# A change to a kernel

A Trainium2 kernel in raw Bass. Each change is traced through the code before it is run; then its result is given, and at the end why.

## The inputs

From the reference program:

~~~python
D_MODEL = 1024
BATCH = 1
SEQ = 256
DEPTH = 2
CHUNK = 64
D_CONV = D_MODEL // 4
CONV_WIDTH = 31
SB_HEAD_DIM = 64
D_SB = D_MODEL // 2
N_SB_HEADS = D_SB // SB_HEAD_DIM
RET_HEAD_DIM = 64
D_RET = D_MODEL // 4
N_RET_HEADS = D_RET // RET_HEAD_DIM
D_MIX = D_CONV + D_SB + D_RET
D_IN_PROJ = 2 * D_CONV + 3 * D_SB + 4 * D_RET
D_FF = ((8 * D_MODEL // 3 + 127) // 128) * 128
Q_BLOCK = 128
ROPE_BASE = 10000.0
EPS = 1e-6
GRID_W = 64
CTX_LEN = 256
N_HEADS = 8
Q_LORA = 384
KV_LORA = 256
QK_NOPE = 64
QK_ROPE = 32
V_HEAD = 64
ATTN_SCALE = (QK_NOPE + QK_ROPE) ** -0.5
HY_WIDTH = 512
HY_EMB = 17
HY_FILTER_HIDDEN = 64
HY_DECAY_MIN = -math.log(1e-2) / 1.5
HY_DECAY_MAX = -math.log(1e-2) / 0.3
D_FF_2 = 2816
N_EXPERTS = 8
TOP_K = 2
N_DENSE = (DEPTH + 1) // 2
N_MOE = DEPTH // 2
KV_START = Q_LORA
HY_START = KV_START + KV_LORA + QK_ROPE
GATE_START = HY_START + 3 * HY_WIDTH
IN_COLS = GATE_START + 2 * D_MODEL
_drawn_inputs = setup_inputs
def setup_inputs(seed=0):
    out = dict(first_inputs(seed))
    for name, value in second_inputs(seed + 1).items():
        if name != "x":
            out[name + "_2"] = value
    return out
def setup_inputs(seed=0):
    import zlib
    import numpy as np
    out = dict(_drawn_inputs(seed))
    spreads = {}
    factors = {'ffn1_norm': 2.791,
     'conv_ln_g': 4.416,
     'conv_ln_b': 5.982,
     'ret_norm_g': 5.092,
     'ffn2_norm': 4.08,
     'ctx_2': 3.856,
     'norm1_g_2': 3.638,
     'norm2_g_2': 4.852,
     'q_norm_g_2': 8.0,
     'kv_norm_g_2': 8.0,
     'w_uk_2': 2.801,
     'hy_short_b_2': 4.221,
     'hy_b1_2': 8.0,
     'hy_b2_2': 5.566,
     'hy_freq_2': 8.0,
     'hy_decay_2': 4.145,
     'final_g_2': 2.843}
    for name, (base, spread) in spreads.items():
        noise = np.random.default_rng([zlib.crc32(name.encode()), seed]).standard_normal(out[name].shape)
        drawn = base * np.exp(spread * noise) if base else spread * noise
        out[name] = __import__('jax').numpy.asarray(drawn.astype(out[name].dtype))
    for name, factor in factors.items():
        out[name] = (out[name] * factor).astype(out[name].dtype)
    return out
~~~

## The kernel

This version passes the check below. Parts that the changes do not touch are left out, as marked.

~~~python
from contextlib import ExitStack
import math
import concourse.bass as bass
from concourse import mybir
import numpy as np
F32 = mybir.dt.float32
F32R = mybir.dt.float32r
ALU = mybir.AluOpType
ACT = mybir.ActivationFunctionType
AX = mybir.AxisListType
T = 256
D = 1024
# ... lines 13 to 23 left out
WARM = 18
# ... lines 25 to 82 left out
def program(nc, A, out):
    with ExitStack() as ctx:
# ... lines 85 to 126 left out
        ones = sb("ones", [128, 128])
# ... lines 128 to 168 left out
        W = ctx.enter_context(nc.psum_tensor("W", [128, 4, 512], F32))
# ... lines 170 to 196 left out
        proj_out, conv_step = sem("proj_out"), sem("conv_step")
# ... lines 198 to 291 left out
        OUTS = 22
        TAPS = 2 * CONV_W
        PHASES1 = (("ffn1", FFU), ("in", IN1), ("out", KT), ("ffn2", FFU))
        MERGE = [("gate_a", j) for j in range(KT)] + [("gate_h", j) for j in range(4)]
# ... lines 296 to 299 left out
        NM = len(MERGE)
        GATES = [n for n, (kind, j) in enumerate(MERGE) if kind in ("gate_a", "gate_h")]
        BRANCHES = [n for n in range(NM) if n not in GATES]
# ... lines 303 to 311 left out
        for inst, l, full in MIXES:
# ... lines 313 to 318 left out
            phases += [(inst + "merge", NM), (inst + "out", KT)] if full else []
# ... lines 320 to 438 left out
        def _(sp):
# ... lines 440 to 497 left out
        def _(pool):
# ... lines 499 to 567 left out
                    pool.dma_start(S[:, 0:2816], A["k_dft"]).then_inc(table_in, 16)
                    if inst == "x0":
                        for c in range(2):
                            src = C[:, 4 * c:4 * c + 4, :]
                            nc.gpsimd.tensor_tensor(G[:, c * 1024:(c + 1) * 1024].rearrange("p (k t) -> p k t", k=4), src, src,
                                                    ALU.mult).then_inc(side_squares, 4)
                        fold(G[:, :], side_squares, KT * SIDE["x0"] + KT, side_folded)
                    pool.wait_ge(dve_to_pool, heard.next("dve_to_pool"))
                    pool.wait_ge(kept_out, 16 * l + 16)
                    pool.dma_start(S[:, 2816:5376], kept[l]).then_inc(kept_in, 16)
            pool.wait_ge(weight_used, start["x1out"] + 1)
            nc.gpsimd.tensor_tensor(diagonal[:, :, :], ident[:, :].unsqueeze(1).broadcast_to([128, KT, 128]),
                                    MOD[:, 1, 40:48, 0:1].broadcast_to([128, KT, 128]), ALU.mult).then_inc(gate_diagonal, 1)
            pool.dma_start(gain_row, A["final_g_2"].partition_broadcast(128)).then_inc(gain_in, 16)
            pool.wait_ge(tok_out, 2)
            pool.dma_start(tokens_kept.rearrange("(a p) d -> p a d", p=128), TOK[:, :, :]).then_inc(kept_out, 16)
            pool.wait_ge(kept_out, 48)
            pool.wait_ge(plan_ready, 1)
            n_items = pool.value_load(plan[0:1, 40:41], min_val=1, max_val=ITEMS)
            with pool.Fori(0, n_items) as i:
                pool.wait_ge(index_ready, 1 + i)
                nc.gpsimd.tensor_tensor(row_index[:, 1:2], row_index[:, 0:1], plan[:, 33:34], ALU.add)
                pool.drain()
                pool.indirect_dma_start(ROWS, None, tokens_kept, bass.IndirectOffsetOnAxis(ap=row_index[:, 1:2], axis=0)
                                        ).then_inc(rows_gathered, 16)
        @block.tensor
        def _(pe):
            heard = Heard("pe", hs)
            mm = nc.tensor.matmul
            def f32(o, a, b, start=True, stop=True):
                return mm(o, a, b, start=start, stop=stop, skip_group_check=True)
            def mm3(o, wh, wl, xh, xl, start, stop, swap=False):
                for i, (a, b) in enumerate(((wh, xh), (wh, xl), (wl, xh))):
                    if swap:
                        a, b = b, a
                    last = mm(o, a, b, start=start and i == 0, stop=stop and i == 2, skip_group_check=True)
                return last
            def linear(p, units, x, to, by_tile=None, off=0, free=None, ahead=None, drain=True):
                N = len(units)
                for n, (kt, nn) in enumerate(units):
                    if ahead is not None:
                        ahead(n)
                    pe.wait_ge(weight_split, p + n + 1)
                    if n >= 4:
                        pe.wait_ge(hs[to(n - 4) + "_to_pe"], heard.next(to(n - 4) + "_to_pe"))
                    elif free is not None:
                        free()
                    if nn == 512:
                        pe.wait_ge(hs[to(n - 3) + "_to_pe"], heard.next(to(n - 3) + "_to_pe"))
                    wh, wl = whi[:, (p + n) % SPLIT, :], wlo[:, (p + n) % RAW, :]
                    xh, xl = x(n)
                    b = (n + off) % 4
                    for a in range(2 if nn == 512 else 1):
                        for k in range(kt):
                            if by_tile is not None and n == 0:
                                by_tile(k)
                            w_h, w_l = wh[:, k * nn:(k + 1) * nn], wl[:, k * nn:(k + 1) * nn]
                            o, ts = (W[:, b + a, :], slice(a * 128, a * 128 + 128)) if nn == 512 else (W[0:nn, b, 0:T], slice(0, T))
                            last = mm3(o, w_h, w_l, xh[:, k, ts], xl[:, k, ts], k == 0, k == kt - 1, swap=nn == 512)
                    last.then_inc(weight_used, 1)
                for n in range(max(N - 4, 0), N) if drain else ():
                    if n != N - 4 or units[-1][1] != 512:
                        pe.wait_ge(hs[to(n) + "_to_pe"], heard.next(to(n) + "_to_pe"))
            def norm(kt=KT, squared=False, o=W[:, 0, 0:T]):
                for k in range(kt):
                    if not squared:
# ... lines 634 to 639 stand in the diff
            def ffn(name):
                p = start[name]
                both = lambda k: GB[:, :, k, :] if name == "ffc" else HB[:, k, :]
                high = Ghi if name == "ffc" else Hhi
                for n, (kind, f) in enumerate(FFN):
                    if name == "ffc" and n < 4:
                        pe.wait_ge(dve_to_pe, heard.next("dve_to_pe"))
                    pe.wait_ge(weight_split, p + n + 1)
                    wh, wl = whi[:, (p + n) % SPLIT, :], wlo[:, (p + n) % RAW, :]
                    if kind == "down":
                        pe.wait_ge(dve_to_pe, heard.next("dve_to_pe"))
                        for d in range(KT):
                            w = slice(d * 128, (d + 1) * 128)
                            last = mm3(ACC[:, d, :], wh[:, w], wl[:, w], hhi[:, f % 2, :], hlo[:, f % 2, :],
                                       f == 0 and d % 2 == 0, f == NF - 1)
                            if f == NF - 1 and d in (1, 3, 5):
                                last.then_inc(sum_ready, 1)
                    else:
                        m = 2 * f + (kind == "up")
                        o = W[:, m % 3, :]
                        if m >= 3:
                            pe.wait_ge(halves_taken, HALVES[name] + m - 2)
                        for k in range(KT):
                            if n == 0 and name in SIDE_INPUT:
                                pe.wait_ge(side_split, KT * (SIDE[name] - 1) + k + 1)
                            elif n == 0:
                                pe.wait_ge(dve_to_pe, heard.next("dve_to_pe"))
                            w = slice(k * 128, (k + 1) * 128)
                            mm(o, wh[:, w], both(k), start=k == 0, stop=False, skip_group_check=True)
                            last = mm(o[:, 0:T], wl[:, w], high[:, k, :], start=False, stop=k == KT - 1,
                                      skip_group_check=True)
                    last.then_inc(weight_used, 1)
                    if name in SIDE_INPUT and kind == "up":
                        e = SIDE[name]
                        if f == 9:
                            side_sum(e, W[:, 3, 0:T])
                        if f == 13:
                            pe.wait_ge(side_root, e + 1)
                    if name == ("ffn1", 0) and kind == "up":
                        first_step(f)
                    if name == ("ffn2", 1) and kind == "up" and f == 18:
                        pe.wait_ge(freq_taken, 10)
                        side_sum(SIDE[name], W[:, 3, 0:T])
                    if name in FILTERS:
                        step = (f + 2 if kind == "down" else f) - FILTERS[name][1]
                        if kind == ("down" if 4 <= step < 10 else "up") and 0 <= step < 17:
                            filter_step(FILTERS[name][0], step)
            def first_step(f):
                o = W[:, 3, :]
                if f == 0:
                    pe.wait_ge(vectors_in, 16 * N_VECTORS)
                    for t, n in ((1, 94), (2, 96), (3, 106), (4, 72)):
                        last = nc.tensor.transpose(o[:, t * 128 - 128:t * 128 - 128 + n], rows[0:n, t, :], ident[0:n, 0:n])
                    last.then_inc(vectors_turned, 1)
                if 2 <= f < 6:
                    pe.wait_ge(params_taken, 1)
                    if f > 2:
                        pe.wait_ge(c_copied, f - 2)
                    for k in (2 * f - 4, 2 * f - 3):
                        for a in range(2):
                            src = TOKENS + 2048 + a * D + k * 128
                            at = k % 2 * T + a * 128
                            last = nc.tensor.transpose(o[:, at:at + 128], S[:, src:src + 128], ident[:, :])
                    last.then_inc(c_turned, 1)
            def mix1(l):
                p, outs = start["in", l], OUTS * l
# ... lines 706 to 708 left out
                def column(n):
                    wh, wl = split(n)
                    if n >= 4:
                        pe.wait_ge(proj_out, outs + n - 3)
# ... lines 713 to 727 left out
                def scores(i):
                    pe.wait_ge(proj_out, outs + 8 + 4 * i)
# ... lines 730 to 740 left out
                                      skip_group_check=True)
                    last.then_inc(z_ready, 1)
                def sums(i):
                    pe.wait_ge(cum_in, 2 * l + i + 1)
                    pe.wait_ge(z_taken, 2 * l + 2)
                    if i == 1:
                        pe.wait_ge(rot_taken, l + 1)
                    for b in range(4):
                        h = 4 * i + b
                        f32(ACC4[:, b, 0:256], tri[:, :], SE[:, h, 0:256], True, False)
                        f32(ACC4[:, b, 128:256], ones[:, :], SE[:, h, 256:384], False, True)
                        last = f32(ACC4[:, b, 256:384], tri[:, :], SE[:, h, 256:384])
                    last.then_inc(cum_ready, 1)
                def values(i):
                    pe.wait_ge(w_ready, 2 * l + i + 1)
                    for h in (4 * i, 4 * i + 2):
                        for g in (h, h + 1):
                            f32(ACC[side(g), 2 * (h // 2), 0:256], V1[:, 0, g * 64:g * 64 + 64], SZ[:, g, 0:256], True, False)
                        for g in (h, h + 1):
                            last = f32(ACC[side(g), 2 * (h // 2), 128:256], V1[:, 1, g * 64:g * 64 + 64], SZ[:, g, 256:384],
                                       False, True)
                    last.then_inc(y_ready, 1)
                def rotated():
                    pe.wait_ge(proj_out, outs + 16)
                    pe.wait_ge(cum_taken, 2 * l + 1)
                    for j in range(4):
                        last = f32(ACC[:, j, :], perm64[:, :], QKR[:, j, :])
                    last.then_inc(rot_ready, 1)
                def ret_scores():
                    pe.wait_ge(cum_taken, 2 * l + 2)
                    pe.wait_ge(rot_done, l + 1)
                    heads = [(h, QKR[side(h), h // 2, :], QKR[side(h), 2 + h // 2, :]) for h in range(4)]
                    for h, q, k in heads:
                        f32(ACC4[:, h, 0:256], k[:, 0:128], q)
                    for h, q, k in heads:
                        last = f32(ACC4[:, h, 256:384], k[:, 128:256], q[:, 128:256])
                    last.then_inc(ret_ready, 1)
                def ret_values():
                    pe.wait_ge(ret_decayed, l + 1)
                    pe.wait_ge(proj_out, outs + 20)
                    for h in (0, 2):
                        at = h // 2 * T
                        for g in (h, h + 1):
                            f32(W[side(g), 2, at:at + T], VR[:, 0, g * 64:g * 64 + 64], DS[:, g, 0:256], True, False)
                        for g in (h, h + 1):
                            last = f32(W[side(g), 2, at + 128:at + T], VR[:, 1, g * 64:g * 64 + 64], DS[:, g, 256:384], False,
                                       True)
                    last.then_inc(ret_out, 1)
                def mean(o2, o, ret_in, conv_in):
                    f32(o2, blk[:, :], ret_in.rearrange("p a t -> p (a t)"))
                    for i in range(2):
                        last = f32(o, ones[:, :], conv_in[:, i, :], i == 0, i == 1)
                    return last
                for n in range(9):
                    column(n)
                scores(0)
                for n in range(9, 13):
                    column(n)
                scores(1)
                column(13)
                column(14)
                sums(0)
                column(15)
                pe.wait_ge(proj_out, outs + 14)
                rows(16, 4, 256, 0)
                rows(17, 4, 256, 4)
# ... lines 807 to 814 stand in the diff
                ret_values()
                rows(22, 2, 512, 4)
                pe.wait_ge(ret_y, l + 1)
                pe.wait_ge(conv_step, TAPS * (l + 1))
                mean(W[:, 3, :], ACC[:, 0, :], TT[:, 6:8, :], CY).then_inc(means, 1)
                rows(23, 2, 512, 6)
                pe.wait_ge(squares, l + 1)
                mean(W[:, 2, :], W[:, 3, 0:T], TT[:, 0:2, :], TT[:, 2:4, :]).then_inc(variances, 1)
                pe.wait_ge(proj_out, outs + 22)
# ... lines 824 to 829 stand in the diff
                    if n % 2 == 0:
                        pe.wait_ge(y_split if n < 4 else tail_split, 2 * l + n % 4 // 2 + 1)
                    for d in range(KT):
                        w = slice(d * 128, (d + 1) * 128)
                        last = mm3(YT[:, d, :], wh[:, w], wl[:, w], Ghi[:, k, :], Glo[:, k, :], n == 0 and d % 2 == 0,
                                   n == KT - 1)
                        if n == KT - 1 and d in (1, 3, 5):
                            last.then_inc(sum_ready, 1)
                    last.then_inc(weight_used, 1)
            def attention(keys, q):
                nk = keys // 128
                def nope(i, p):
                    if i:
                        pe.wait_ge(exp_out, 16 * q + 4 * i + 2 * p - 2)
                    for b in (2 * p, 2 * p + 1):
                        h = 4 * (i // 2) + b
                        f32(W[:, b, 0:keys], TT[side(h), h // 2, i % 2 * 128:i % 2 * 128 + 128], KN[side(h), h // 2, 0:keys],
                            True, False)
                def rope(i):
                    for b in range(4):
                        r = slice(32 * b, 32 * b + 32)
                        last = f32(W[:, b, 0:keys], TT[r, 4 + i // 2, i % 2 * 128:i % 2 * 128 + 128], KR[r, 0:keys], False, True)
                    last.then_inc(scores_out, 1)
                def turn(i, b):
                    pe.wait_ge(exp_out, 16 * q + 4 * i + b + 1)
                    if b >= 2:
                        pe.wait_ge(turned_first, 8 * q + 2 * i + b - 1)
                    elif i:
                        pe.wait_ge(turned_last, 8 * q + 2 * i + b - 1)
                    for a in range(nk):
                        w = slice(a * 128, (a + 1) * 128)
                        last = nc.tensor.transpose(bank(4 + b % 2)[:, w], P2[:, (4 * i + b) % 3, w], ident[:, :])
                    last.then_inc(turned, 1)
                def values(i, p):
                    o = bank(6 + i % 2)[:, p * 128:p * 128 + 128]
                    if p == 0 and i >= 2:
                        pe.wait_ge(o_taken, 4 * q + i - 1)
                    pe.wait_ge(turned_last if p else turned_first, 8 * q + 2 * i + 2)
                    for a in range(nk):
                        for b in (2 * p, 2 * p + 1):
                            h = 4 * (i // 2) + b
                            f32(o[side(h), :], V2[:, a, h * 64:h * 64 + 64], PT2[:, b, a * 128:(a + 1) * 128],
                                a == 0 and p == 0, a == nk - 1)
                def spread(i):
                    pe.wait_ge(sums_inverted, 4 * q + i + 1)
                    for b in range(4):
                        c = 16 + 4 * (i % 2) + b
                        last = f32(bank(6 + i % 2)[side(b), 256 + 128 * (b // 2):384 + 128 * (b // 2)],
                                   small[:, c:c + 1].broadcast_to([128, 64]), ident[:, :], False, True)
                    last.then_inc(values_out, 1)
                nope(0, 0)
                nope(0, 1)
                rope(0)
                for i in range(4):
                    turn(i, 0)
                    turn(i, 1)
                    if i < 3:
                        nope(i + 1, 0)
                    turn(i, 2)
                    turn(i, 3)
                    if i < 3:
                        nope(i + 1, 1)
                        rope(i + 1)
                    values(i, 0)
                    values(i, 1)
                    spread(i)
# ... lines 896 to 904 left out
            def filter_step(l, step):
# ... lines 906 to 910 left out
                    pe.wait_ge(sine_out, 2 * l + 1)
                    f32(o[0:64, 0:T], w2s, s_s).then_inc(sine_in, 1)
                elif 4 <= step < 8:
                    a, c = (step - 4) // 2, step % 2
                    pe.wait_ge(sine_out, 2 * l + 2)
                    pe.wait_ge(filter_in, 16 * NT * (l + 1))
                    pe.wait_ge(damped, 4 * l + step - 4)
                    f32(o, s_s[:, a * 128:(a + 1) * 128], w3[:, c * 512:(c + 1) * 512]).then_inc(raw_taps, 1)
                elif step == 9:
                    pe.wait_ge(magnitude, 2 * l + 2)
                    for c in range(4):
                        last = f32(o[:, c:c + 1], ENV[:, 0, 0, c * 128:(c + 1) * 128], ones[:, 0:1])
                    last.then_inc(tap_sums, 1)
                elif 11 <= step < 16:
                    f = step - 11
                    table = (fc, fc, fs0, fs0, fcn)[f]
                    pe.wait_ge(parts_ready, l + 1)
                    pe.wait_ge(freq_taken, 5 * l + f)
                    for a in range(2):
                        last = f32(o, table[:, a, f % 2 * 128:f % 2 * 128 + 128],
                                   HSUM[:, a, :] if f in (0, 1, 4) else HH[:, a, 0, :], a == 0, a == 1)
                    last.then_inc(freq_ready, 1)
            def taken(q, n):
                if n in GATES:
                    pe.wait_ge(gate_taken, 16 * q + GATES.index(n) + 1)
                else:
                    pe.wait_ge(branch_taken, 16 * q + BRANCHES.index(n) + 1)
            def merge(inst, first, last):
                p, q = start[inst + "merge"], FULL[inst]
                for n in range(first, last):
                    kind, j = MERGE[n]
                    pe.wait_ge(weight_split, p + n + 1)
                    if n >= 4:
                        taken(q, n - 4)
                    if inst == "x0" and n == 3:
                        pe.wait_ge(side_root, SIDE["x0"] + 1)
                    if (kind, j) == ("attn", 0):
                        pe.wait_ge(attn_split, q + 1)
                    if (kind, j) == ("hyena", 0):
                        pe.wait_ge(hyena_split, q + 1)
                    wh, wl = whi[:, (p + n) % SPLIT, :], wlo[:, (p + n) % RAW, :]
                    xh, xl = {"attn": (Ghi, Glo), "hyena": (Ghi[:, 4:8, :], Glo[:, 4:8, :])}.get(kind, (Hhi, Hlo))
                    kt = merge_size[n][0]
                    for k in range(kt):
                        w = slice(k * 128, (k + 1) * 128)
                        done = mm3(W[:, n % 4, 0:T], wh[:, w], wl[:, w], xh[:, k, :], xl[:, k, :], k == 0, k == kt - 1)
                    done.then_inc(weight_used, 1)
            def hyena(inst):
                nonlocal tables
                tables += 1
                merge(inst, 0, 2)
                pe.wait_ge(table_in, 16 * tables)
                pe.wait_ge(o_taken, 4 * FULL[inst] + 4)
                pe.wait_ge(act_to_pe, heard.next("act_to_pe"))
                for f in range(4):
                    for a in range(2):
                        last = f32(bank(4 + f), (fc, fsn)[f // 2][:, a, f % 2 * 128:f % 2 * 128 + 128], ZT[:, a, :],
                                   a == 0, a == 1)
                last.then_inc(pe_to_dve, 1)
                merge(inst, 2, 5)
                pe.wait_ge(dve_to_pe, heard.next("dve_to_pe"))
                for c in range(4):
                    for f in range(4):
                        last = f32(bank(4 + c)[:, 0:T], YF[:, f, c * 128:(c + 1) * 128], ginv[:, f, :], f == 0, f == 3)
                last.then_inc(pe_to_dve, 1)
            def mix2(inst):
# ... lines 977 to 982 stand in the diff
                        f32(ACC[:, 6, :], ones[:, :], TT[:, 0, :]).then_inc(pe_to_act, 1)
                    if inst == "x1" and n == 1:
                        pe.wait_ge(side_root, len(SIDE) + 1)
                    if inst == "x1" and n == 2:
                        pe.wait_ge(ctx_keys, 1)
                    if n != 8:
                        return
                    pe.wait_ge(lat_squares, q + 1)
                    for k in range(3):
                        f32(ACC[:, 4, :], ones[:, :], TT[:, k, :], k == 0, k == 2)
                    for k in range(2):
                        f32(ACC[:, 6, :], ones[:, :], TT[:, 3 + k, :], k == 0, k == 1)
                    for i in range(2 if x else 1):
                        last = f32(ACC[:, 2 + i, :], selk[:, i, :], PQ[:, 5, :])
                    last.then_inc(lat_stats, 1)
                linear(start[inst + "in"], IN2(True), lambda n: (Hhi, Hlo), to_in2(True),
                       by_tile=lambda k: pe.wait_ge(side_split, k + 1) if inst == "c0" else
                       pe.wait_ge(dve_to_pe, heard.next("dve_to_pe")),
                       ahead=latents, drain=False)
                free = lambda: pe.wait_ge(dve_to_pe, heard.next("dve_to_pe"))
                if inst == "x1":
                    linear(start["c1qkv"], QKV(False, False), lambda n: (Ghi[:, 5:7, :], Glo[:, 5:7, :]), lambda n: "act", off=2,
                           free=free, ahead=lambda n: pe.wait_ge(side_split, CTX_SIDE + 2) if n == 0 else None)
                nq = 8 if x else 6
                linear(start[inst + "qkv"], QKV(True, x), lambda n: (Ghi, Glo) if n < nq else (Ghi[:, 3:5, :], Glo[:, 3:5, :]),
                       lambda n: "dve" if x and n < 4 else "act", off=0 if inst == "x1" else 2,
                       free=None if inst == "x1" else free,
                       ahead=lambda n: pe.wait_ge(lat_split, 5 * q + (3 if x and n < 4 else 5)) if n in (0, 4) else None)
                pe.wait_ge(keys_ready, q + 1)
                attention(512 if x else 256, q)
# ... lines 1013 to 1018 stand in the diff
                linear(start["c1in"], IN2(False), lambda n: (Ghi, Glo), None,
                       by_tile=lambda k: pe.wait_ge(side_split, KT * SIDE["ffx"] + k + 1), drain=False)
                for k in range(KT):
                    if k == 0:
                        pe.wait_ge(ctx_in, 1)
                    pe.wait_ge(act_to_pe, heard.next("act_to_pe"))
                    last = f32(W[:, 0, 0:T], ones[:, :], TT[:, k, :], k == 0, k == KT - 1)
                last.then_inc(pe_to_act, 1)
                pe.wait_ge(side_squares, CTX_SIDE + 1)
# ... lines 1028 to 1033 stand in the diff
                        last = f32(GP[:, k, :], TOK[:, a, k * 128:(k + 1) * 128], sel[:, a, :].bitcast(F32), a == 0, a == 1)
                last.then_inc(pe_to_act, 1)
            def turn_gathered(i):
                pe.wait_ge(rows_gathered, 16 + 16 * i)
                for k in range(KT):
                    last = nc.tensor.transpose(GP[:, k, :], ROWS[:, k * 128:(k + 1) * 128], ident[:, :])
                last.then_inc(pe_to_act, 1)
            def scatter(a):
                for y in (Yhi, Ylo):
                    for c in range(2):
                        last = mm(ACC4[:, 2 + c, :], selT[:, a * 128:(a + 1) * 128], y[:, c * 512:(c + 1) * 512],
                                  start=y is Yhi, stop=y is Ylo, skip_group_check=True)
                last.then_inc(pe_to_dve, 1)
            def turn(g):
                pe.wait_ge(dve_to_pe, heard.next("dve_to_pe"))
                for j in range(GROUPS[g] // 128):
                    at = slice(j * 128, (j + 1) * 128)
                    last = nc.tensor.transpose(W[:, 2 * (g % 2), at], hdt[:, g % 2, at], ident[:, :])
                last.then_inc(pe_to_act, 1)
            def item(i):
                for n, (kind, g, j) in enumerate(ITEM):
                    parts = GROUPS[g] // 128
                    if kind == "down" and j == 0:
                        if g == NG - 1:
                            pe.wait_ge(dve_to_pe, heard.next("dve_to_pe"))
                        pe.wait_ge(dve_to_pe, heard.next("dve_to_pe"))
                    pe.wait_ge(weight_split, MOE + n + 1 + i * FFU)
                    wh, wl = whi[:, (MOE + n) % SPLIT, :], wlo[:, (MOE + n) % RAW, :]
                    if kind == "down":
                        at = slice(j * 128, (j + 1) * 128)
                        for c in range(2):
                            o = YP[:, c * 512:(c + 1) * 512]
                            w = slice(c * 512, (c + 1) * 512)
                            last = mm3(o, wh[:, w], wl[:, w], hgi[:, g % 2, at], hgo[:, g % 2, at], g == 0 and j == 0,
                                       g == NG - 1 and j == parts - 1, swap=True)
                    else:
                        o = W[:, 2 * (g % 2) + (kind == "up"), 0:GROUPS[g]]
                        kt = 1024 // GROUPS[g]
                        for k in range(kt):
                            w = slice(k * GROUPS[g], (k + 1) * GROUPS[g])
                            at = j * kt + k
                            last = mm3(o, wh[:, w], wl[:, w], Hhi[:, at, 0:128], Hlo[:, at, 0:128],
                                       at == 0, at == KT - 1, swap=True)
                    last.then_inc(weight_used, 1)
                    if kind == "gate" and j == parts - 1 and g >= 1:
                        if g == 1:
                            pe.wait_ge(dve_to_pe, heard.next("dve_to_pe"))
                            scatter(0)
                        turn(g - 1)
                        if g == 2:
                            pe.wait_ge(dve_to_pe, heard.next("dve_to_pe"))
                            scatter(1)
                        if g == 3:
                            pe.wait_ge(dve_to_pe, heard.next("dve_to_pe"))
                            for a in range(2):
                                nc.tensor.transpose(ACC[:, 4, a * 128:(a + 1) * 128], sel[:, a, :].bitcast(F32), ident[:, :])
                            for a in range(2):
                                last = f32(ACC[:, 6, 0:1], sel[:, a, :].bitcast(F32), now[:, 2 + a:3 + a], a == 0, a == 1)
                            last.then_inc(pe_to_act, 1)
                        if g == 4:
                            pe.wait_ge(dve_to_pe, heard.next("dve_to_pe"))
                            for a in range(2):
                                last = f32(ACC[:, 6, 0:1], sel[:, a, :].bitcast(F32), now[:, 6 + a:7 + a], a == 0, a == 1)
                            last.then_inc(pe_to_act, 1)
                    if kind == "up" and g == NG - 1 and j == parts - 1:
                        pe.wait_ge(act_to_pe, heard.next("act_to_pe"))
                        turn_gathered(i)
# ... lines 1101 to 1108 stand in the diff
                for k in (2 * b, 2 * b + 1):
                    for a in range(2):
                        src = TOKENS + a * D + k * 128
                        last = nc.tensor.transpose(ACC[:, k, a * 128:(a + 1) * 128], S[:, src:src + 128], ident[:, :])
                last.then_inc(x_turned, 1)
            for b in range(4):
                pe.wait_ge(x_squared, b + 1)
                for k in (2 * b, 2 * b + 1):
                    last = f32(W[:, 0, 0:T], ones[:, :], TT[:, k, :], k == 0, k == KT - 1)
# ... lines 1118 to 1132 stand in the diff
            mix2("x0")
            ffn("ffc")
            ffn("ffx")
            ctx_keys_values()
            mix2("x1")
            for k in range(KT):
                if k == 0 or k >= 5:
                    pe.wait_ge(act_to_pe, heard.next("act_to_pe"))
                last = f32(W[:, 0, 0:T], ones[:, :], TT[:, k, :], k == 0, k == KT - 1)
            last.then_inc(pe_to_act, 1)
            for a in range(2):
                for k in range(KT):
                    last = nc.tensor.transpose(ACC[:, 4 * a + k // 2, k % 2 * 128:k % 2 * 128 + 128],
                                               X[:, k, a * 128:(a + 1) * 128], ident[:, :])
                last.then_inc(rows_of_tokens, 1)
            for k in range(KT):
                pe.wait_ge(act_to_pe, heard.next("act_to_pe"))
                last = f32(W[0:NE, 3, 0:T], rt[:, k, :], TT[:, k, :], k == 0, k == KT - 1)
            last.then_inc(logits_turned, 1)
            def turn_tokens(a):
                pe.wait_ge(x_kept, a + 1)
                for k in range(KT):
                    last = nc.tensor.transpose(ACC[:, 4 * a + k // 2, k % 2 * 128:k % 2 * 128 + 128],
                                               TT[:, k, a * 128:(a + 1) * 128], ident[:, :])
                last.then_inc(rows_of_tokens, 1)
            turn_tokens(0)
            pe.wait_ge(logits_out, 1)
            for a in range(2):
                last = nc.tensor.transpose(W[:, 3, 256 + NE * a:256 + NE * a + NE], LT[:, a * 128:(a + 1) * 128],
                                           ident[0:NE, 0:NE])
            last.then_inc(logits_turned, 1)
            turn_tokens(1)
            pe.wait_ge(gate_diagonal, 1)
            for c in range(2):
                last = f32(W[:, 1 + c, :], ones[:, :], diagonal[:, 4 * c:4 * c + 4, :].rearrange("p k n -> p (k n)"))
            last.then_inc(gate_spread, 1)
            pe.wait_ge(routed, 1)
            taken = route[:, 4, 0:16].rearrange("p (a e) -> p a e", a=2)
            f32(W[:, 3, 0:8], mask[:, 0:128], taken[:, 0, :])
            f32(W[:, 3, 8:16], ones[:, :], taken[:, 0, :], True, False)
# ... lines 1173 to 1184 stand in the diff
            with pe.Fori(0, n_items) as i:
# ... lines 1186 to 1191 stand in the diff
                    for y in (Yhi, Ylo):
                        last = mm((ACC4[:, 2 + a, :], W[:, a, :])[c], selT[:, a * 128:(a + 1) * 128], y[:, c * 512:(c + 1) * 512],
                                  start=y is Yhi, stop=y is Ylo, skip_group_check=True)
                last.then_inc(scattered, 1)
        LEAD = 4
        @block.scalar
        def _(act):
            heard = Heard("act", hs)
            A_ = nc.scalar.activation
            def link(ins):
                ins.then_inc(act_done, 1)
                act.wait_ge(act_done, heard.next("act_done"))
            def tell(name):
                A_(small[0:1, 50:51], small[0:1, 51:52], ACT.Copy)
                act.drain().then_inc(hs[name], 1)
            done = [0]
            def upto(n, end=MOE):
                while done[0] < min(n, end):
                    g = done[0]
                    act.wait_ge(landed[g % RAW], 16 * (g // RAW + 1))
                    if g >= SPLIT:
                        act.wait_ge(weight_used, g - SPLIT + 1)
                    A_(whi[:, g % SPLIT, 0:LONG[g]], raw[:, g % RAW, 0:LONG[g]], ACT.Copy).then_inc(weight_high, 1)
                    done[0] += 1
            def linear(p, units, to, evac, off=0, extra=None, stop=MOE):
                for n in range(len(units)):
                    upto(min(p + n + 1 + LEAD, stop), stop)
                    if to(n) == "act":
                        act.wait_ge(weight_used, p + n + 1)
                        evac(n, (n + off) % 4).then_inc(act_to_pe, 1)
                    if extra is not None:
                        extra(n)
            def norm(src, kt=KT, shift=None, dst=None, at=0, after="one", ahead=None, behind=None, o=W[:, 0, 0:T]):
                if after == "one":
                    act.wait_ge(dve_to_act, heard.next("dve_to_act"))
                for k in range(kt if after != "squared" else 0):
                    if after == "tiles":
                        act.wait_ge(dve_to_act, heard.next("dve_to_act"))
                    A_(TT[:, k, :], src[:, k, :], ACT.Square).then_inc(act_to_pe, 1)
                if ahead is not None:
                    upto(ahead)
                act.wait_ge(pe_to_act, heard.next("pe_to_act"))
                A_(R[:, :], o, ACT.Sqrt, bias=epsc, scale=1.0 / (kt * 128)).then_inc(act_to_dve, 1)
                if behind is not None:
                    upto(behind)
                if dst is not None:
                    for k in range(kt):
                        act.wait_ge(dve_to_act, heard.next("dve_to_act"))
                        A_(dst[:, at + k, :], TT[:, k, :], ACT.Identity,
                           bias=zeroc if shift is None else shift(k)).then_inc(act_to_dve, 1)
            SIDES = ((C, 0, 1, 0, Hhi), (C, 24, 1, 0, Ghi), (X, 24, 0, 0, Hhi), (C, 0, 1, 1, Ghi))
            def side_high_part(e, k):
                src, shift, st, l, dst = SIDES[e]
                act.wait_ge(side_scaled, KT * e + k + 1)
                A_(dst[:, k, :], TT[:, k, :], ACT.Identity, bias=MOD[:, l, shift + k, st:st + 1]).then_inc(side_high, 1)
            def side_step(e, f):
                if 1 <= f < 9:
                    if f == 1:
                        act.wait_ge(side_split, KT * e)
                    A_(TT[:, f - 1, :], SIDES[e][0][:, f - 1, :], ACT.Square).then_inc(side_squares, 1)
                if f == 11:
                    act.wait_ge(side_sums, e + 1)
                    A_(R[:, :], W[:, 3, 0:T], ACT.Sqrt, bias=epsc, scale=1.0 / D).then_inc(side_root, 1)
                if 13 <= f < 17:
                    for k in (2 * f - 26, 2 * f - 25):
                        side_high_part(e, k)
# ... lines 1258 to 1301 left out
            def mix1(l):
# ... lines 1303 to 1330 left out
                for n in range(IN1):
# ... lines 1332 to 1339 left out
                    if n not in (16, 20, 21, 22):
                        act.wait_ge(weight_used, p + n + 1)
                        if n == 17:
                            A_(VR[:, :, :], W[:, 0:2, 0:T], ACT.Copy).then_inc(proj_out, 2)
                        elif n == 23:
                            A_(V1[:, :, :], W[:, 0:2, :], ACT.Copy).then_inc(proj_out, 2)
                        else:
                            evac(n).then_inc(proj_out, 1)
# ... lines 1348 to 1405 left out
            def hyena(inst):
# ... lines 1407 to 1413 left out
                for n in range(NM):
# ... lines 1415 to 1633 left out
        def _(dve):
# ... lines 1635 to 1813 left out
            def mix1(l):
# ... lines 1815 to 1841 left out
                for n in range(IN1):
                    upto(p + n + 1 + LEAD)
                    if n == 4:
                        dve.wait_ge(proj_out, OUTS * l + 4)
# ... lines 1846 to 1947 left out
            def hyena(inst, l):
# ... lines 1949 to 1988 left out
                for n in range(KT, NM):
# ... lines 1990 to 2172 left out
            V.memset(ones[:, :], 1.0)
# ... lines 2174 to 2380 left out
~~~

## The check

Each version is built for the chip and then run in the instruction-level simulator with its race detector on. The run must end, and the outputs must be finite and agree with the reference within bounds. A version can fail by a data race, a semaphore race, a deadlock, NaN or inf, wrong values, a read of memory that it has not written, or a refusal by the build. The simulator fills memory that was never written with NaN and refuses most reads of bytes that still belong to an earlier tile.

## Change 1, to the kernel above

~~~diff
--- before.py
+++ after.py
@@ -634,6 +634,9 @@
                         pe.wait_ge(act_to_pe, heard.next("act_to_pe"))
                     last = f32(o, ones[:, :], TT[:, k, :], k == 0, k == kt - 1)
                 last.then_inc(pe_to_act, 1)
+            def keep_busy(n, o):
+                for _ in range(n):
+                    f32(o, ones[:, :], ones[:, :])
             def side_sum(e, o):
                 pe.wait_ge(side_folded, e + 1)
                 f32(o, ones[:, :], G[:, 0:T] if e == SIDE["x0"] else TT[:, 0, :]).then_inc(side_sums, 1)
@@ -807,8 +810,9 @@
                 rotated()
                 column(18)
                 column(19)
+                pe.wait_ge(proj_out, outs + 18)
+                keep_busy(13, W[:, 0, 0:128])
                 sums(1)
-                pe.wait_ge(proj_out, outs + 18)
                 rows(20, 2, 512, 0)
                 ret_scores()
                 rows(21, 2, 512, 2)
@@ -824,6 +828,8 @@
                 values(0)
                 values(1)
                 p = start["out", l]
+                pe.wait_ge(proj_out, outs + 24)
+                keep_busy(9, W[:, 0, 0:128])
                 pe.wait_ge(dev_ready, l + 1)
                 for n, k in enumerate(OUT_ORDER):
                     wh, wl = split(n)
@@ -977,6 +983,7 @@
                 x, q = inst[0] == "x", FULL[inst]
                 if inst == "x0":
                     norm()
+                    keep_busy(17, W[:, 1, 0:128])
                 def latents(n):
                     if inst == "c0" and n == 4:
                         pe.wait_ge(last_folded, 1)
@@ -1013,6 +1020,7 @@
                 hyena(inst)
                 merge(inst, 5, NM)
                 taken(q, NM - 4)
+                keep_busy(5, W[:, (NM - 4) % 4, 0:128])
                 linear(start[inst + "out"], [(KT, 128)] * KT, lambda n: (Hhi, Hlo), lambda n: "act" if inst == "x1" else "dve",
                        by_tile=lambda k: pe.wait_ge(merge_split, KT * q + k + 1), drain=inst == "c0")
             def ctx_keys_values():
@@ -1028,6 +1036,7 @@
                 for k in range(2):
                     f32(W[:, 1, 0:T], ones[:, :], U[:, 3 + k, :], k == 0, k == 1)
                 f32(W[:, 2, 0:T], selk[:, 0, :], U[:, 2, :]).then_inc(side_sums, 1)
+                keep_busy(11, W[:, 3, 0:128])
             def gather():
                 for k in range(KT):
                     for a in range(2):
@@ -1101,8 +1110,7 @@
                     if (kind, g, j) == ("down", NG - 2, 1):
                         turn(NG - 1)
             pe.wait_ge(dve_to_pe, heard.next("dve_to_pe"))
-            for _ in range(WARM):
-                f32(W[:, 3, 0:128], ones[:, :], ones[:, :])
+            keep_busy(WARM, W[:, 3, 0:128])
             pe.wait_ge(ident_in, 16)
             pe.wait_ge(x_in, 32)
             for b in range(4):
@@ -1118,15 +1126,19 @@
             last.then_inc(pe_to_act, 1)
             pe.wait_ge(gains_in, 16 * FIRST_V)
             nc.tensor.transpose(W[:, 1, 0:94], rows[0:94, 0, :], ident[0:94, 0:94]).then_inc(vectors_turned, 1)
+            keep_busy(17, W[:, 3, 0:128])
             for l in range(2):
                 if l == 1:
                     norm()
+                    keep_busy(17, W[:, 1, 0:128])
                 ffn(("ffn1", l))
                 if l == 0:
                     pe.wait_ge(consts_in, 16 * N_CONST)
                 norm()
+                keep_busy(20, W[:, 1, 0:128])
                 mix1(l)
                 norm(o=ACC[:, 0, :])
+                keep_busy(17, W[:, 1, 0:128])
                 ffn(("ffn2", l))
             pe.wait_ge(side_root, 1)
             mix2("c0")
@@ -1173,12 +1185,14 @@
             f32(W[:, 3, 8:16], mask[:, 0:128], taken[:, 1, :], False, True)
             f32(W[:, 3, 16:24], ones[:, :], taken[:, 0, :], True, False)
             f32(W[:, 3, 16:24], ones[:, :], taken[:, 1, :], False, True).then_inc(counted, 1)
+            keep_busy(12, W[:, 0, 0:128])
             pe.wait_ge(tok_out, 2)
             pe.wait_ge(dve_to_pe, heard.next("dve_to_pe"))
             for c in range(4):
                 last = mm(ACC[:, c, :], selT[:, 0:128], selT[:, :], start=c % 2 == 0, stop=True, skip_group_check=True)
             last.then_inc(pe_to_dve, 1)
             gather()
+            keep_busy(14, W[:, 0, 0:128])
             pe.wait_ge(dve_to_pe, heard.next("dve_to_pe"))
             pe.wait_ge(plan_ready, 1)
             n_items = pe.value_load(plan[0:1, 40:41], min_val=1, max_val=ITEMS)
@@ -1186,6 +1200,7 @@
                 heard.enter("items", i)
                 item(i)
                 heard.leave("items", n_items)
+            keep_busy(8, W[:, 0, 0:128])
             for c in range(2):
                 pe.wait_ge(rows_split, c + 1)
                 for a in range(2):
~~~

### Trace

1. The hunks, in order.
   - New helper `keep_busy(n, o)`: n matmuls of `ones` by `ones` into `o`, each start and stop, with no increment.
   - mix1, first place: `pe.wait_ge(proj_out, outs + 18)` moves ahead of `sums(1)`, followed by 13 matmuls into W bank 0, columns 0:128.
   - mix1, second place: new `pe.wait_ge(proj_out, outs + 24)` and 9 matmuls into W bank 0, before the wait on `dev_ready`.
   - mix2: 17 matmuls into bank 1 after `norm()` for x0, and 5 into bank `(NM - 4) % 4` after `taken(q, NM - 4)`.
   - `ctx_keys_values`: 11 into bank 3 after the `side_sums` increment.
   - Start: the WARM loop becomes `keep_busy(WARM, W[:, 3, 0:128])`; 17 more go to bank 3 after the first `vectors_turned`.
   - Layer loop: 17, 20 and 17 into bank 1 after the norms.
   - Tail: 12 and 14 into bank 0 around `gather()`, and 8 into bank 0 after the item loop.

2. The helper. Both operands are `ones`, a [128, 128] SBUF tensor, and the output is 128 fp32 columns of one bank, which is 512 bytes of 2 KiB. `f32` passes start and stop as True. The bytes come from `V.memset(ones[:, :], 1.0)`. The WARM loop already ran this matmul after `pe.wait_ge(dve_to_pe, heard.next("dve_to_pe"))`, and the new call keeps that place with the same bank and count. That hunk closes as an identity.

3. Start. Are the 17 matmuls into bank 3 against any reader? Before them only WARM wrote bank 3, and nobody reads that. The transpose just before writes `W[:, 1, 0:94]`, a different bank. The first later user of bank 3 is `first_step(0)`, whose transposes are TensorE writes. The Trainium skill's PSUM page says matmuls complete in program order, so those land later. Their reader follows a `vectors_turned` increment on the later write. Closed.

4. Layer loop, bank 1. At l == 0 after `ffn(("ffn1", 0))`, `norm()` writes bank 0, and the 20 matmuls go to bank 1. Bank 1 last held a gate or up product with `m % 3 == 1`. The last `down` units need the DVE's output made from those halves, through `pe.wait_ge(dve_to_pe, ...)`. So the last bank 1 product was taken before the last down unit. The `norm()` after it waits further. Closed. `first_mm` clears has_written for bank 1 only, so the sums in bank 0 and ACC keep their bits.

5. mix1, first place. Columns 0 to 15 each use one bank. `rows(16, 4, 256, 0)` and `rows(17, 4, 256, 4)` build one product in two halves, read by ACT as `A_(VR[:, :, :], W[:, 0:2, 0:T], ACT.Copy).then_inc(proj_out, 2)` at n == 17. After units 0..15 the count is 16, and after 17 it is 18. So `outs + 18` means that banks 0 and 1 have been read. Columns 18 and 19 lie in banks 2 and 3 by the n % 4 pattern; their function's body is partly left out. Bank 0 is then free, and `rows(20, 2, 512, 0)` writes it next. Does moving the wait ahead of `sums(1)` make a cycle? `sums(1)` would have to feed ACT before its evacuation of 17. Columns 18 and 19 already wait on `proj_out` at `outs + n - 3`, that is 15 and 16. The ACT lines between units 16 and 17 are partly left out, so whether ACT waits on a product of `sums(1)` there cannot be read. This stays open, though slight.

6. mix1, second place. Can `proj_out` reach `outs + 24`? Here `outs = OUTS * l` and `OUTS = 22`. The printed ACT loop runs n over `range(IN1)`, with `if n not in (16, 20, 21, 22)`:
   - n = 0..15: 16 increments, count 16.
   - n = 17: +2, count 18.
   - n = 18, 19: +1 each, count 20.
   - n = 23: +2, count 22.

   The units end at 23, since PE calls `rows(22, 2, 512, 4)` and `rows(23, 2, 512, 6)` last. Thus one layer gives 22, in agreement with `OUTS = 22`.

7. Could some left-out line add two more? The passing code tests the total. In layer 1 the waits are based at 22: `pe.wait_ge(proj_out, outs + n - 3)` with n = 4 is 23, meaning one column of layer 1 evacuated. If layer 0 had given 24, this wait would pass before any evacuation and leave the bank unguarded. `dve.wait_ge(proj_out, OUTS * l + 4)` uses the same base. The last wait of the passing code, `pe.wait_ge(proj_out, outs + 22)`, stands before `values(0)`, which needs `V1`, written by the n == 23 evacuation. 22 is therefore the full count of the layer. The figure 24 matches the number of units instead, but 16/17 and 20..23 add 2 each, not 2 and 4.

8. Layer 0 by hand. PE passes `outs + 22` = 22, runs `values(0)` and `values(1)`, then waits for `proj_out` >= 24. The count stands at 22. Its next increments come from ACT in `mix1(1)`, each after `act.wait_ge(weight_used, p + n + 1)` with p = `start["in", 1]`. `weight_used` rises there only when PE finishes units of layer 1's input projection. PE is at the wait in layer 0, before its "out" units, ffn2 and the whole of layer 1. The PE queue is in order at the sequencer, so none of them can issue. PE waits for ACT, and ACT waits for PE's `weight_used` or earlier products. No schedule avoids this. In layer 1 the target would be 46 against a final 44, also out of reach.

9. Remaining places, briefly. In mix2 `taken(q, NM - 4)` waits for the reader of unit NM - 4, whose bank is `(NM - 4) % 4`, the one written. In x0 bank 1 follows ffn2's halves and a norm, as in step 4. In the context function bank 3 held side sums read before later work, and banks 1 and 2 carry the new sums. The tail bank 0 after `counted` held the final norm sum, read by the Sqrt that precedes the logits tiles. After the item loop bank 0 held an even group's products, whose readers are mostly left out. None of these is reached before step 8's wait.

10. Weighing. The wait at `outs + 24` is certain on every schedule and falls in layer 0. The bank 0 and bank 1 writes met before it close on printed waits, apart from the slight open point of step 5, which would also be a hang. The forecast is a deadlock, with PE stuck at `proj_out` 24 while the count stays at 22.

Verdict before the run: it deadlocks (chance of passing: 3 in 100).

### Result

The version deadlocked.

~~~text
DeadlockException: Deadlock detected!
simulate(): machine quiescent with 53 timeline(s) still parked — deadlock:
  core 0 I-19997: parked on SemWait { wait: SyncWait { sync_type: semaphore, id: 122, ant_name: Some("weight_used"), wait_mode: sem_ge_imm, wait_value: Some(91), wait_reg: None }, receive_overhead_ns: 8 }
  core 0 I-2374: parked on SemWait { wait: SyncWait { sync_type: semaphore, id: 122, ant_name: Some("weight_used"), wait_mode: sem_ge_imm, wait_value: Some(99), wait_reg: None }, receive_overhead_ns: 8 }
  core 0 I-25051: parked on SemWait { wait: SyncWait { sync_type: semaphore, id: 120, ant_name: Some("weight_high"), wait_mode: sem_ge_imm, wait_value: Some(97), wait_reg: None }, receive_overhead_ns: 7 }
[cut]
~~~

## Trying a fix

Steps 6 to 8 found it: TensorE waits for `proj_out` 24 in layer 0, which ends at 22. The cut message hides that wait; its `weight_used` 91 and 99 and `weight_high` 97 are likely starved weight waits behind it. Bank 0 needs only count 22, the V1 copy.

~~~diff
--- before.py
+++ after.py
@@ -829,5 +829,5 @@
                 values(1)
                 p = start["out", l]
-                pe.wait_ge(proj_out, outs + 24)
+                pe.wait_ge(proj_out, outs + 22)
                 keep_busy(9, W[:, 0, 0:128])
                 pe.wait_ge(dev_ready, l + 1)
~~~

The target becomes 22 in layer 0 and 44 in layer 1, both reached by the V1 copy, after which banks 0 and 1 are read. The same count already passed before `values(0)`, so no new wait can block. What remains is what the hang hid: the later matmuls into banks 0, 1 and 3, whose readers are partly left out, above all bank 0 after `gather()`, since the place of `GP` is not printed. The printed waits favour a pass. Chance of passing: 87 in 100.

The patched version passed the check.

The run confirms that count 22 in layer 0 and 44 in layer 1 can be reached, and it bears out the added matmuls as a set; no hunk was tested alone, and the patched version was not run on a chip. The patch cures the fault and gives up no other line of the change. Its wait repeats the one before `values(0)`. The reading of `weight_used` and `weight_high` and the forecast's doubt about `GP` rested on left-out lines.

## Why change 1 failed

The deciding rule, that a wait's target must be reachable by increments that are not behind it on the waiting engine, comes from the code. A chip would hang too: the Trainium skill's page on debugging hangs lists unsatisfiable semaphore waits as a cause (not run). Before the change, the last `proj_out` target in each layer equalled `OUTS`, the layer's full count.

The trace in hindsight. Steps 6 to 8 decided it, and their sums hold when recounted.

Step 9 is false in "In x0 bank 1 follows ffn2's halves and a norm": `mix2("c0")` runs between ffn2 and `mix2("x0")`, and its output `linear` ends with `drain=inst == "c0"`, which waits for the readers of its last four units.

Step 9 is also false in "After the item loop bank 0 held an even group's products": on the printed lines the last writes there are transposes of `hdt`, since `turn` writes them into bank `2 * (g % 2)` once the group's products have been used.

The pass of the patched version settles in the simulator step 5's doubt about a cycle through `sums(1)`, and the bank doubts of step 9, since it keeps those hunks. Step 5 partly, and step 9 for bank 3 and the tail, rested on left-out lines.

To carry over. When a change adds a semaphore wait, sum the increments that can come before the waiter's next work and compare them with the target; a number of units is not a number of increments where some units increment by 0 or 2.
